# A change to a kernel

A Trainium2 kernel in raw Bass. Each change is traced through the code before it is run; then its result is given, and at the end why.

## The inputs

From the reference program:

~~~python
D_MODEL = 1024
BATCH = 1
SEQ = 1024
DEPTH = 1
N_BRANCH = 4
BW = 256
EPS = 1e-6
RWKV_HEADS = 4
RWKV_HEAD = BW // RWKV_HEADS
RWKV_DECAY_LORA = 64
RWKV_A_LORA = 64
RWKV_SHIFT_WIDTH = 3 * BW + RWKV_DECAY_LORA + RWKV_A_LORA
RWKV_LN_EPS = 64e-5
HGRN_HEADS = 4
HGRN_EXPAND = BW // HGRN_HEADS
HGRN_VHEAD = BW // HGRN_HEADS
HGRN_CHUNK = 64
RET_HEADS = 4
RET_VHEAD = BW // RET_HEADS
RET_QKHEAD = RET_VHEAD // 2
RET_QK = RET_HEADS * RET_QKHEAD
RET_CHUNK = 128
ROPE_BASE = 10000.0
LRU_BLOCKS = 4
LRU_BLOCK = BW // LRU_BLOCKS
CONV_WIDTH = 4
LRU_C = 8.0
IN_SPLITS = (
    BW, BW, BW, RWKV_DECAY_LORA, RWKV_A_LORA, BW,
    BW, BW, BW, BW,
    RET_QK, RET_QK, BW, BW,
    BW, BW,
    N_BRANCH * D_MODEL,
)
IN_WIDTH = sum(IN_SPLITS)
kernel_name = "hybrid_rwkv7_hgrn2_retnet_rglru_trunk"
~~~

The reference program's inputs, by name, type and shape:

~~~text
x: float32 [1, 1024, 1024]
c: float32 [1, 1024]
norm_g: float32 [1, 1024]
w_mod: float32 [1, 1024, 3072]
b_mod: float32 [1, 3072]
w_in: float32 [1, 1024, 7552]
rwkv_mu: float32 [1, 896]
rwkv_w0: float32 [1, 256]
rwkv_w2: float32 [1, 64, 256]
rwkv_a0: float32 [1, 256]
rwkv_a2: float32 [1, 64, 256]
rwkv_kk: float32 [1, 256]
rwkv_ka: float32 [1, 256]
rwkv_rk: float32 [1, 256]
rwkv_ln_g: float32 [1, 256]
rwkv_ln_b: float32 [1, 256]
hgrn_lb: float32 [1, 256]
hgrn_norm_g: float32 [1, 256]
ret_norm_g: float32 [1, 256]
lru_conv_w: float32 [1, 4, 256]
lru_conv_b: float32 [1, 256]
lru_wa: float32 [1, 4, 64, 64]
lru_ba: float32 [1, 256]
lru_wx: float32 [1, 4, 64, 64]
lru_bx: float32 [1, 256]
lru_lam: float32 [1, 256]
w_branch: float32 [1, 4, 256, 1024]
w_out: float32 [1, 1024, 1024]
final_g: float32 [1024]
~~~

## The kernel

This version passes the check below. Parts that the changes do not touch are left out, as marked.

~~~python
from contextlib import ExitStack
import numpy as np
import concourse.bass as bass
from concourse import mybir
F32 = mybir.dt.float32
F32R = mybir.dt.float32r
ACT = mybir.ActivationFunctionType
ALU = mybir.AluOpType
P = 128
T = 1024
D = 1024
BW = 256
KT = D // P
HALF = 512
NT = T // P
C = 64
RET_SCALE = 32 ** -0.5
EPS = 1e-6
RWKV_LN_EPS = 64e-5
LEVELS = (64, 32, 16, 8, 4, 2, 1)
NLOW = 6
AR, AK, AV, AWA, AG = 0, 2, 4, 6, 7
BQ, BF, BI, BG = 9, 11, 13, 15
CQ, CK, CV, CG = 17, 18, 19, 21
DX, DG = 23, 25
MG = 27
PARAMS = (("c", 8), ("norm_g", 8), ("b_mod", 16), ("mu", 7), ("w0", 2), ("a0", 2), ("kk", 2), ("ka", 2),
          ("rk", 2), ("ln_g", 2), ("ln_b", 2), ("lb", 2), ("hgrn_g", 2), ("ret_g", 2), ("conv_w", 8),
          ("conv_b", 2), ("ba", 2), ("bx", 2), ("lam", 2), ("eps", 1), ("ln_eps", 1), ("gamma_c", 1))
TABLES = (("ident", 128), ("blockones", 128), ("perm", 128), ("xi", 128), ("zeta", 128), ("decay", 512),
          ("low", NLOW * 32), ("m_rwkv", 128), ("lev", 4 * 32), ("up1", 32), ("eye", 32), ("half", 2), ("ret_head", 4))
def columns(fields):
    at, n = {}, 0
    for name, k in fields:
        at[name] = (n, n + k)
        n += k
    return at, n
PCOL, NPAR = columns(PARAMS)
TCOL, NTAB = columns(TABLES)
PROJ = {DX: 0, DX + 1: 1, DG: 2, DG + 1: 3, AR: 8, AR + 1: 9, AK: 10, AK + 1: 11, AV: 12, AV + 1: 13, AWA: 16,
        CQ: 20, CK: 21, CG: 6, CG + 1: 7, CV: 6, CV + 1: 7, BI: 10, BI + 1: 11, BQ: 0, BQ + 1: 1, AG: 2, AG + 1: 3,
        BG: 10, BG + 1: 11}
TIME_MAJOR = {CV: (22, 0), CV + 1: (22, 1), BI: (8, 0), BI + 1: (8, 1)}
GATED = (DG, DG + 1, CG, CG + 1, AG, AG + 1, BG, BG + 1)
BULK_D = [DX, DX + 1, DG, DG + 1]
BULK_A = [AR, AR + 1, AK, AK + 1, AV, AV + 1, AWA]
BULK_C = [CQ, CK, CV, CV + 1, CG, CG + 1]
BULK_B = [BF, BF + 1, AG, AG + 1, BI, BI + 1, BQ, BQ + 1, BG, BG + 1]
FIRST = len(BULK_D)
MERGE_BRANCHES = (3, 2, 0, 1)
MERGE_TILES = [(b, m) for b in MERGE_BRANCHES for m in (4, 5, 6, 7, 2, 3, 0, 1)]
BULK = (BULK_D + BULK_A + BULK_C + [MG + 8 * b + m for b, m in MERGE_TILES[:16]] + BULK_B
        + [MG + 8 * b + m for b, m in MERGE_TILES[16:]])
BULK_AT = {ct: n for n, ct in enumerate(BULK)}
Y_SLOT = {3: 2, 2: 6, 0: 2, 1: 10}
MERGED = 16
Y_HI = {3: 0, 2: 2, 0: 0, 1: 2}
Y_LO_COUNT = {3: (2, 2), 2: (4, 4), 0: (6, 6), 1: (8, 10)}
def build(nc, ins, out_d):
    x_d, w_mod_d, w_in_d, w_branch_d, w_out_d = (ins[n] for n in ("x", "w_mod", "w_in", "w_branch", "w_out"))
    with ExitStack() as ctx:
        def sb(name, shape, dt=F32):
            return ctx.enter_context(nc.sbuf_tensor(name, shape, dt))
        def sem(name):
            return ctx.enter_context(nc.semaphore(name))
        counts = {}
        def after(s):
            counts[s.name] = counts.get(s.name, 0) + 1
            return counts[s.name]
        s_params_landed = sem("params_landed")
        s_x_landed = [sem(f"x_landed{i}") for i in range(8)]
        s_mod_acc = sem("mod_acc")
        s_w_mod_landed = [sem(f"w_mod_landed{i}") for i in range(8)]
        s_w4_ready = sem("w4_ready")
        s_hn_a_ready = sem("hn_a_ready")
        s_tables_landed = sem("tables_landed")
        s_lru_w_zero = sem("lru_w_zero")
        s_lru_w_landed = sem("lru_w_landed")
        s_w_lo_ready = sem("w_lo_ready")
        s_w_landed = [sem(f"w_landed{i}") for i in range(2)]
        s_br_done = sem("br_done")
        s_w_branch_landed = [sem(f"w_branch_landed{i}") for i in range(2)]
        s_y_ready = [sem(f"y_ready{i}") for i in range(4)]
        s_y_hi_ready = sem("y_hi_ready")
        s_y_lo_ready = sem("y_lo_ready")
        s_w_branch_ready = sem("w_branch_ready")
        s_gate_acc = sem("gate_acc")
        s_pool_step = sem("pool_step")
# ... lines 89 to 103 left out
        s_xn_turned = sem("xn_turned")
        s_ones_ready = sem("ones_ready")
        s_mod_done = sem("mod_done")
        s_mod_read = sem("mod_read")
# ... lines 108 to 166 left out
        s_cond_ready = sem("cond_ready")
# ... lines 168 to 214 left out
        slots = sb("slots", [P, 24, T])
# ... lines 216 to 223 left out
        bank = [ctx.enter_context(nc.psum_tensor(f"bank{i}", [P, HALF], F32)) for i in range(8)]
        def slot(i):
            return slots[:, i, :]
        def pair(i):
            return slots[:, i:i + 2, :]
        def pc(name, j=0):
            a = PCOL[name][0] + j
            return par[:, a:a + 1]
        def pcs(name):
            a, b = PCOL[name]
            return par[:, a:b]
        def tb(name):
            a, b = TCOL[name]
            return tab[:, a:b]
        def st(a, n):
            return stage[:, a:a + n]
        ident, blockones = tb("ident"), tb("blockones")
        cond, ssq, rs, gs, sh = (small[:, a:a + 8] for a in (0, 8, 16, 24, 32))
# ... lines 242 to 244 left out
        ones = small[:, 70:71]
        e_last = [small[:, 72 + 2 * i:74 + 2 * i] for i in range(2)]
        acc = [slot(i) for i in range(2)]
        w_mod = [slot(2 + i) for i in range(8)]
# ... lines 249 to 268 left out
        def m13(h):
            return m_all[:, h % 2, 0, h // 2, :]
        def m24(h):
            return m_all[:, h % 2, 1, h // 2, :]
        UU = st(3844, 256).rearrange("p (h t) -> p h t", h=4)
        Ud = st(4100, 128).rearrange("p (h t) -> p h t", h=4)
        Td = st(4228, 128).rearrange("p (h t) -> p h t", h=4)
        G = st(4356, 128)
# ... lines 277 to 292 left out
        OUT_W = (12, 13, 14, 15, 8, 9, 0, 1)
        def over(name, at, dt=F32):
            return nc.alloc_sbuf_tensor_at(name, [P, T], dt, offset=at)[:, :]
        row = 4 * T
        def first_w(name, s0):
            return nc.alloc_sbuf_tensor_at(name, [P, 4, 4 * P], F32R, offset=slots_at + row * s0)[:, :, :]
# ... lines 299 to 302 left out
        out_w_lo = [over(f"out_w_lo{k}", slots_at + row * s, F32R) for k, s in enumerate(OUT_W)]
        out_w_hi = [over(f"out_w_hi{k}", (stage_at if k < 4 else slots_at) + row * k, F32R) for k in range(KT)]
        gate_w = [slot(4 + i) for i in range(4)]
        ones2 = st(4 * T, P)
# ... lines 307 to 312 left out
        merged_hi = [hn_hi[:, i, :] for i in range(2)]
        merged_lo = [hn_lo[:, i, :] for i in range(2)]
        xr = [over(f"xr{i}", hn_hi_at + row * (2 + i)) for i in range(4)]
        final_g = over("final_gain", hn_hi_at + row * 6)
        fin_tmp = over("fin_tmp", hn_hi_at + row * 7)
        fin_squares = over("fin_squares", hn_lo_at + row * 2)
        block = ctx.enter_context(nc.Block())
        @block.sync
        def _(sp):
            sp.dma_start(par[:, :], ins["params"]).then_inc(s_params_landed, 16)
            for i in range(NT // 2):
                sp.dma_start(slot(MERGED + i), x_d[0, i * P:(i + 1) * P, :]).then_inc(s_x_landed[i], 16)
            for half in range(2):
                for k in range(KT):
                    if half:
                        sp.wait_ge(s_mod_acc, k + 1 if k < KT - 1 else 9)
                    src = w_mod_d[0, k * P:(k + 1) * P, 0:2 * D].rearrange("p (g c) -> p g c", g=2)
                    sp.dma_start(w_mod[k].rearrange("p (g c) -> p g c", g=2),
                                 src[:, :, half * HALF:(half + 1) * HALF]).then_inc(s_w_mod_landed[k], 16)
                if half:
                    for i in range(NT // 2, NT):
                        sp.dma_start(slot(MERGED + i), x_d[0, i * P:(i + 1) * P, :]).then_inc(s_x_landed[i], 16)
                src = w_in_d[0, half * 512:(half + 1) * 512, DX * P:(DX + 4) * P]
                sp.dma_start(w4_raw[half], src.rearrange("(k p) c -> p k c", p=P)).then_inc(s_w_landed[half], 16)
            merge = 0
            for bi, ct in enumerate(BULK):
                if bi < FIRST:
                    continue
                if bi == FIRST:
                    for src, dst in ((ins["tables"][:, P:], tab[:, P:]), (ins["wa2"], wa2[:, :]),
                                     (ins["reset64"], reset)):
                        sp.dma_start(dst, src).then_inc(s_tables_landed, 16)
                    sp.wait_ge(s_lru_w_zero, 1)
                    for g, name in enumerate(("lru_wa", "lru_wx")):
                        for q in range(4):
                            j, r = q // 2, slice(64 * (q % 2), 64 * (q % 2) + 64)
                            sp.dma_start(lru_w[r, 2 * g + j, r], ins[name][0, q, :, :]).then_inc(
                                s_lru_w_landed, 16)
                for p in range(2):
                    if bi > FIRST:
                        sp.wait_ge(s_w_lo_ready, 2 * (bi - FIRST) + p - 1)
                    else:
                        sp.wait_ge(s_w4_ready, 4 * p + 1)
                    src = w_in_d[0, p * 512:(p + 1) * 512, ct * P:(ct + 1) * P]
                    sp.dma_start(w_raw[p][:, :, :], src.rearrange("(k p) c -> p k c", p=P)).then_inc(
                        s_w_landed[p], 16)
                if ct >= MG:
                    b, m = MERGE_TILES[merge]
                    if merge >= 2:
                        sp.wait_ge(s_br_done, 2 * (merge - 1))
                    src = w_branch_d[0, b, :, m * P:(m + 1) * P]
                    sp.dma_start(w_branch[merge % 2][:, :, :], src.rearrange("(k p) c -> p k c", p=P)).then_inc(
                        s_w_branch_landed[merge % 2], 16)
                    merge += 1
        @block.gpsimd
        def _(pool):
            nc.gpsimd.memset(lru_w[:, :, :], 0.0).then_inc(s_lru_w_zero, 1)
            def split_out_w(k):
                pool.wait_ge(s_x_landed[k], 32)
                if k < 4:
                    pool.wait_ge(s_y_ready[1], 4)
                else:
                    pool.wait_ge(s_gate_acc, 8)
                nc.gpsimd.tensor_copy(out_w_hi[k], out_w_raw[k]).then_inc(s_pool_step, 1)
                pool.wait_ge(s_pool_step, after(s_pool_step))
                nc.gpsimd.tensor_tensor(out_w_lo[k], out_w_raw[k], out_w_hi[k].bitcast(F32), ALU.subtract).then_inc(s_out_w_ready, 1)
            def split_y(b, j, cols, y_hi_count):
                pool.wait_ge(s_y_hi_ready, y_hi_count)
                lo = y_lo[Y_SLOT[b]][:, j, cols]
                nc.gpsimd.tensor_tensor(lo, slot(Y_SLOT[b] + j)[:, cols], y_hi[:, Y_HI[b] + j, cols].bitcast(F32),
                                        ALU.subtract).then_inc(s_y_lo_ready, 1)
            merge = 0
            for p in range(2):
                pool.wait_ge(s_w_landed[p], 16)
                if p:
                    pool.wait_ge(s_mod_acc, 15)
                for q in range(FIRST):
                    cols = slice(q * P, (q + 1) * P)
                    nc.gpsimd.tensor_copy(w4_hi[p][:, :, cols], w4_raw[p][:, :, cols]).then_inc(s_pool_step, 1)
                    pool.wait_ge(s_pool_step, after(s_pool_step))
                    nc.gpsimd.tensor_tensor(w4_lo[p][:, :, cols], w4_raw[p][:, :, cols],
                                            w4_hi[p][:, :, cols].bitcast(F32), ALU.subtract).then_inc(s_w4_ready, 1)
            for u in range(9, 16, 2):
                o = (slice(None), u % 8, slice((u // 8) * HALF, (u // 8 + 1) * HALF))
                pool.wait_ge(s_hn_hi_ready, u + 1)
                pool.wait_ge(s_hn_f32_ready, u - 3)
                nc.gpsimd.tensor_tensor(hn_lo[o], hn_f32[u % 4], hn_hi[o].bitcast(F32), ALU.subtract).then_inc(s_hn_odd_ready, 1)
            for bi in range(FIRST, len(BULK)):
                for p in range(2):
                    pool.wait_ge(s_w_landed[p], 16 * (bi - FIRST + 2))
                    if bi > FIRST:
                        if p == 0:
                            pool.wait_ge(s_w_first_used, bi - FIRST)
                        else:
                            pool.wait_ge(s_proj_done, 2 * bi)
                    nc.gpsimd.tensor_copy(w_hi[p][:, :, :], w_raw[p][:, :, :]).then_inc(s_w_hi_ready, 1)
                    pool.wait_ge(s_w_hi_ready, after(s_w_hi_ready))
                    nc.gpsimd.tensor_tensor(w_lo[p][:, :, :], w_raw[p][:, :, :],
                                            w_hi[p][:, :, :].bitcast(F32), ALU.subtract).then_inc(s_w_lo_ready, 1)
                if BULK[bi] >= MG:
                    b, m = MERGE_TILES[merge]
                    h, z = merge % 2, merge // 2
                    pool.wait_ge(s_w_branch_landed[h], 16 * (z + 1))
                    nc.gpsimd.tensor_copy(w_branch_hi[h][:, :, :], w_branch[h][:, :, :]).then_inc(s_pool_step, 1)
                    pool.wait_ge(s_pool_step, after(s_pool_step))
                    nc.gpsimd.tensor_tensor(w_branch_lo[h][:, :, :], w_branch[h][:, :, :],
                                            w_branch_hi[h][:, :, :].bitcast(F32), ALU.subtract)\
# ... lines 420 to 423 left out
                    elif merge == 24:
                        for q in range(4):
                            split_y(b, q % 2, slice(q // 2 * HALF, (q // 2 + 1) * HALF), 7 + q)
                    merge += 1
                if bi > len(BULK) - KT:
                    split_out_w(bi - (len(BULK) - KT) - 1)
                if BULK_AT[MG + 8 * 3 + 6] <= bi < BULK_AT[MG + 8 * 3 + 6] + 2:
                    j = bi - BULK_AT[MG + 8 * 3 + 6]
                    pool.wait_ge(s_ret_norm_ready, 4 * j + 4)
                    nc.gpsimd.tensor_tensor(slot(18 + j), slot(18 + j), slot(16 + j), ALU.mult).then_inc(s_pool_step, 1)
                    pool.wait_ge(s_pool_step, after(s_pool_step))
                    nc.gpsimd.tensor_scalar(slot(18 + j), slot(18 + j), pc("ret_g", j), None, ALU.mult)\
                        .then_inc(s_pool_step, 1)
                    pool.wait_ge(s_pool_step, after(s_pool_step))
                    pool.wait_ge(s_evac, 2 * (BULK_AT[CG] + j + 1))
                    nc.gpsimd.tensor_tensor(slot(6 + j), slot(18 + j), slot(6 + j), ALU.mult).then_inc(s_y_ready[2], 1)
                    pool.wait_ge(s_y_ready[2], j + 1)
                    nc.gpsimd.tensor_copy(y_hi[:, Y_HI[2] + j, :], slot(6 + j)).then_inc(s_y_hi_ready, 1)
                    split_y(2, j, slice(0, T), 3 + j)
            split_out_w(KT - 1)
        @block.tensor
        def _(pe):
            mm = pe.matmul
            state = {"bi": FIRST, "merge": 0, "piece": 0, "turned": 0, "after_merge": False}
            def project(count):
                for _ in range(count):
# ... lines 450 to 452 left out
                    if state["after_merge"]:
                        pe.wait_ge(s_merged, 2 * state["merge"])
                        pe.wait_ge(s_evac, 2 * bi)
                        state["after_merge"] = False
                    elif bi >= 2:
                        pe.wait_ge(s_evac, 2 * bi - 2)
# ... lines 459 to 461 left out
            def turn_tile(ct):
                bi = BULK_AT[ct]
                for n in range(2):
                    pe.wait_ge(s_evac, 2 * bi + n + 1)
                    for i4 in range(4):
                        last = pe.transpose(bank[(0 if bi % 2 == 0 else 2) + n][:, i4 * P:(i4 + 1) * P],
                                            slot(PROJ[ct])[:, n * HALF + i4 * P:n * HALF + (i4 + 1) * P], ident)
                    last.then_inc(s_tm_turned, 1)
                state["turned"] += 1
            def stream(bi, ct, banks, parts=(0, 1, 2, 3), ks=(0, 1, 2, 3)):
                for p in range(2):
                    for n in range(2):
                        if 2 * p + n not in parts:
                            continue
                        if n == 0 and 0 in ks:
                            pe.wait_ge(s_w_lo_ready, 2 * (bi - FIRST) + p + 1)
                        o = bank[banks[n]][:, :]
                        for k4 in ks:
                            k = 4 * p + k4
                            for q, (h, w) in enumerate(((hn_hi, w_hi), (hn_lo, w_hi), (hn_hi, w_lo))):
                                last = mm(o, w[p][:, k4, :], h[:, k, n * HALF:(n + 1) * HALF],
                                          start=(p == 0 and k4 == 0 and q == 0), stop=(p == 1 and k4 == 3 and q == 2))
                        if 3 not in ks:
                            continue
                        if p == 1:
                            last.then_inc(s_proj_done, 1)
                        elif n == 1:
                            last.then_inc(s_w_first_used, 1)
                if 3 in parts and 3 in ks:
                    state["bi"] += 1
            def project_part(part):
                bi = state["bi"]
                if part == 0:
                    pe.wait_ge(s_evac, 2 * bi - 2)
                    if BULK[bi - 2] in TIME_MAJOR:
                        pe.wait_ge(s_tm_ready, 2 * state["turned"])
                stream(bi, BULK[bi], (0, 1) if bi % 2 == 0 else (2, 3), (part,))
            def fill(count):
                for _ in range(count):
                    merge_piece(state["piece"] % 10)
                    state["piece"] += 1
            def merge_piece(piece):
# ... lines 504 to 514 left out
                if mi:
                    pe.wait_ge(s_merged, 2 * mi - 1 + n)
                hi, lo = y_hi[:, Y_HI[b]:Y_HI[b] + 2, n * HALF:(n + 1) * HALF], y_lo[y][:, :, n * HALF:(n + 1) * HALF]
                w_h, w_l = w_branch_hi[mi % 2], w_branch_lo[mi % 2]
                for k in range(2):
                    for q, (w, h) in enumerate(((w_h, hi), (w_h, lo), (w_l, hi))):
                        last = mm(bank[2 + n][:, :], w[:, k, :], h[:, k, :], start=(k == 0 and q == 0),
                                  stop=(k == 1 and q == 2))
                last.then_inc(s_br_done, 1)
                if n == 1:
                    state["merge"] += 1
                    state["after_merge"] = True
            def turn_x(u):
                n, k = u // 8, u % 8
                if 4 <= u < 8:
                    pe.wait_ge(s_hn_a_ready, u - 3)
                elif u >= 8:
                    pe.wait_ge(s_hn_f32_ready, u - 7)
                    pe.wait_ge(s_hn_hi_ready, u - 3)
                if u == 8:
                    pe.wait_ge(s_xn_ready, 8)
                for i4 in range(4):
                    last = pe.transpose(bank[4 + u % 4][:, i4 * P:(i4 + 1) * P],
                                        slot(MERGED + 4 * n + i4)[:, k * P:(k + 1) * P], ident)
                last.then_inc(s_xn_turned, 1)
            def modulation(half, o):
                for m in range(8):
                    if m % 4 == 0:
                        pe.wait_ge(s_mod_acc, 9 * half + 8 + m // 4)
                    last = mm(o[:, m:m + 1], acc[half][:, m * P:(m + 1) * P], ones, start=True, stop=True)
                last.then_inc(s_mod_done, 1)
            def hn_tile(u):
                if u < 8:
                    pe.wait_ge(s_hn_even_ready, u + 1)
                elif u % 2 == 0:
                    pe.wait_ge(s_hn_even_ready, 8 + (u - 8) // 2 + 1)
                else:
                    pe.wait_ge(s_hn_odd_ready, (u - 9) // 2 + 1)
            def first_products(n, k, q):
                p, k4 = k // 4, k % 4
                cols = slice(q * P, (q + 1) * P)
                for z, (h, w) in enumerate(((hn_hi, w4_hi), (hn_lo, w4_hi), (hn_hi, w4_lo))):
                    last = mm(bank[q][:, :], w[p][:, k4, cols], h[:, k, n * HALF:(n + 1) * HALF],
                              start=(k == 0 and z == 0), stop=(k == KT - 1 and z == 2))
                if k == KT - 1:
                    last.then_inc(s_proj_done, 1)
            def warm(count):
                for _ in range(count):
                    mm(bank[0][:, 0:P], ident, ident, start=True, stop=True)
            pe.wait_ge(s_ident_landed, 16)
            pe.wait_ge(s_x_rms, 1)
            warm(20)
            pe.wait_ge(s_xn_ready, 4)
            for u in range(4):
                turn_x(u)
            pe.wait_ge(s_ones_ready, 1)
            modulation(0, bank[3])
            warm(10)
            for k in range(2):
                hn_tile(k)
                for q in range(2):
                    if k == 0:
                        pe.wait_ge(s_w4_ready, q + 1)
                    first_products(0, k, q)
            pe.wait_ge(s_w4_ready, 3)
            for k in range(2):
                first_products(0, k, 2)
            for k in range(2, 4):
                hn_tile(k)
                for q in range(3):
                    first_products(0, k, q)
            for u in range(4, 7):
                turn_x(u)
            pe.wait_ge(s_mod_read, 2)
            pe.wait_ge(s_w4_ready, 4)
            for k in range(4):
                first_products(0, k, 3)
            pe.wait_ge(s_hn_a_ready, 4)
            modulation(1, bank[7])
            pe.wait_ge(s_mod_read, 5)
            turn_x(7)
            for k in range(4, 8):
                hn_tile(k)
                for q in range(2):
                    if k == 4:
                        pe.wait_ge(s_w4_ready, 4 + q + 1)
                    first_products(0, k, q)
            pe.wait_ge(s_w4_ready, 7)
            for k in range(4, 8):
                first_products(0, k, 2)
            for u in range(8, 12):
                turn_x(u)
            pe.wait_ge(s_w4_ready, 8)
            for k in range(4, 8):
# ... lines 609 to 623 left out
            for j in range(2):
                pe.wait_ge(s_conv_ready, j + 1)
                for g in range(2):
                    for n in range(2):
# ... lines 628 to 630 left out
                        if j:
                            pe.wait_ge(s_gates_ready, 2 * g + n + 1)
                        mm(bank[q][:, :], lru_w[:, 2 * g + j, :], slot(4 + j)[:, n * HALF:(n + 1) * HALF],
                           start=True, stop=True).then_inc(s_gates_done, 1)
            project(8)
            project_part(0)
            pe.wait_ge(s_a_tanh, 1)
            for j in range(2):
                for g in range(2):
                    for n in range(2):
# ... lines 641 to 645 left out
                        mm(bank[4 + 2 * g + n][:, :], wa2[r, j * P:(j + 1) * P],
                           slot(16)[r, n * HALF:(n + 1) * HALF], start=True, stop=True).then_inc(s_gates_done, 1)
                project_part(1 + j)
            project_part(3)
            def head_sums(src, turn):
                for j in range(2):
                    pe.wait_ge(s_squares, 2 * turn + j + 1)
                    for n in range(2):
                        mm(bank[4 + 2 * j + n][:, :], blockones,
                           slot(src + j)[:, n * HALF:(n + 1) * HALF], start=True, stop=True).then_inc(s_head_sums, 1)
            pe.wait_ge(s_gates_ready, 16)
            for q in range(2):
                pe.wait_ge(s_evac, 2 * (BULK_AT[CQ + q] + 1))
                for n in range(2):
                    mm(bank[4 + 2 * q + n][:, :], tb("perm"), slot(20 + q)[:, n * HALF:(n + 1) * HALF],
                       start=True, stop=True).then_inc(s_rot_done, 1)
            project(1)
# ... lines 663 to 677 left out
            def ret_scores(i):
                pe.wait_ge(s_ret_q_ready, i + 1)
                if i >= 2:
                    pe.wait_ge(s_ret_p_ready, i - 1)
                mm(bank[5 + i % 2][:, :], slot(21)[:, i * P:(i + 1) * P], ret_q[i % 2], start=True, stop=True).then_inc(s_ret_s_done, 1)
# ... lines 683 to 706 left out
            def turn(o, src):
                return pe.transpose(o, src, ident)
# ... lines 709 to 741 left out
            def each(f):
                for h in range(4):
                    for c in range(2):
                        last = f(h, slice(64 * c, 64 * c + 64), c)
                return last
            def blocks32(f):
                for h in range(4):
                    for q in range(4):
                        last = f(h, slice(32 * q, 32 * q + 32), slice(32 * (q % 2), 32 * (q % 2) + 32),
                                 slice(32 * h, 32 * h + 32), (32 * q, 32 * q))
                return last
# ... lines 753 to 925 left out
            for n in range(2):
                mm(bank[4 + n][:, :], ones2, slot(3)[:, n * HALF:(n + 1) * HALF], start=True, stop=True).then_inc(s_gate_done, 1)
            fill(10)
            def out_products(tt, n, ks):
                for k in ks:
                    for q, (m, w) in enumerate(((merged_hi, out_w_hi), (merged_lo, out_w_hi), (merged_hi, out_w_lo))):
                        last = mm(bank[(2 * tt + n) % 8][:, :], m[tt % 2][:, k * P:(k + 1) * P],
                                  w[k][:, n * HALF:(n + 1) * HALF], start=(k == 2 and q == 0),
                                  stop=(k == 1 and q == 2))
                return last
            pe.wait_ge(s_out_w_ready, KT)
            pe.wait_ge(s_gate_read, 2)
            pe.wait_ge(s_merged, 62)
            pe.wait_ge(s_merged_lo_ready, 1)
            for n in range(2):
                out_products(0, n, range(2, KT))
            pe.wait_ge(s_merged_lo_ready, 2)
            for n in range(2):
# ... lines 944 to 952 left out
        def _(act):
            act.dma_start(ident, ins["tables"][:, 0:P]).then_inc(s_ident_landed, 16)
            def halves(n):
                return slice(n * HALF, (n + 1) * HALF)
            act.wait_ge(s_params_landed, 16)
            nc.scalar.activation(cond, pcs("c"), ACT.Silu).then_inc(s_cond_ready, 1)
            act.wait_ge(s_cond_ready, after(s_cond_ready))
            def squares_of_x(n):
                for i in range(4 * n, 4 * n + 4):
                    act.wait_ge(s_x_landed[i], 16)
                    nc.scalar.activation(scratch, slot(MERGED + i), ACT.Square, accum_out=ssq[:, i:i + 1])\
                        .then_inc(s_squares_step, 1)
                    act.wait_ge(s_squares_step, after(s_squares_step))
                half = slice(4 * n, 4 * n + 4)
                nc.scalar.activation(rs[:, half], ssq[:, half], ACT.Sqrt, scale=1.0 / D, bias=pc("eps"))\
                    .then_inc(s_x_rms, 1)
                act.wait_ge(s_x_rms, after(s_x_rms))
            def normalise_x(n):
                act.wait_ge(s_rs_ready, n + 1)
                for i in range(4 * n, 4 * n + 4):
                    nc.scalar.activation(slot(MERGED + i), slot(MERGED + i), ACT.Copy, scale=rs[:, i:i + 1])\
                        .then_inc(s_xn_ready, 1)
                    act.wait_ge(s_xn_ready, after(s_xn_ready))
            squares_of_x(0)
            normalise_x(0)
            def scaled(o, u):
                act.wait_ge(s_xn_turned, u + 1)
                return nc.scalar.activation(o, bank[4 + u % 4][:, :], ACT.Identity, scale=gs[:, u % 8:u % 8 + 1],
                                            bias=sh[:, u % 8:u % 8 + 1])
            def first_evac(q):
                n, ct = q // FIRST, BULK[q % FIRST]
                act.wait_ge(s_proj_done, q + 1)
                nc.scalar.activation(slot(PROJ[ct])[:, halves(n)], bank[q % FIRST][:, :],
                                     ACT.Silu if ct in GATED else ACT.Copy).then_inc(s_evac, 1)
                act.wait_ge(s_evac, after(s_evac))
            act.wait_ge(s_mod_read, 3)
            for u in range(4):
                scaled(hn_f32[u], u).then_inc(s_hn_a_ready, 1)
                act.wait_ge(s_hn_a_ready, after(s_hn_a_ready))
                nc.scalar.activation(hn_hi[:, u, halves(0)], hn_f32[u], ACT.Copy).then_inc(s_hn_hi_ready, 1)
                act.wait_ge(s_hn_hi_ready, after(s_hn_hi_ready))
            squares_of_x(1)
            act.wait_ge(s_mod_read, 6)
            for u in range(4, 8):
                scaled(hn_hi[:, u, halves(0)], u).then_inc(s_hn_hi_ready, 1)
                act.wait_ge(s_hn_hi_ready, after(s_hn_hi_ready))
            normalise_x(1)
            act.wait_ge(s_mod_done, 2)
            first_evac(0)
            first_evac(1)
            for u in range(8, 16):
                scaled(hn_hi[:, u % 8, halves(1)], u).then_inc(s_hn_hi_ready, 1)
                act.wait_ge(s_hn_hi_ready, after(s_hn_hi_ready))
                if u in (9, 11):
                    first_evac(2 + (u - 9) // 2)
            act.wait_ge(s_params_ready, 1)
            nc.scalar.activation(sc2, sc1, ACT.Exp, scale=-1.0).then_inc(s_params_exp, 1)
            act.wait_ge(s_params_exp, after(s_params_exp))
            act.wait_ge(s_params_ready, 2)
            nc.scalar.activation(lball, sc4, ACT.Exp).then_inc(s_params_exp, 1)
            act.wait_ge(s_params_exp, after(s_params_exp))
            state = {"bi": FIRST, "merge": 0}
# ... lines 1015 to 1030 left out
            def evac_turned(ct, turned):
                bi = BULK_AT[ct]
                s0, j = TIME_MAJOR[ct]
                dst = pair(s0).rearrange("p a t -> p (a t)").rearrange("p (i c) -> p i c", i=NT)
                for n in range(2):
                    act.wait_ge(s_tm_turned, 2 * turned + n + 1)
                    nc.scalar.activation(dst[:, 4 * n:4 * n + 4, j * P:(j + 1) * P],
                                         bank[(0 if bi % 2 == 0 else 2) + n][:, :].rearrange("p (i c) -> p i c", c=P),
                                         ACT.Copy).then_inc(s_tm_ready, 1)
                    act.wait_ge(s_tm_ready, after(s_tm_ready))
            def merge_gate():
                bi, mi = state["bi"], state["merge"]
                for n in range(2):
                    act.wait_ge(s_proj_done, 2 * bi + n + 1)
                    if mi:
                        act.wait_ge(s_merged, 2 * (mi - 1) + n + 1)
                    nc.scalar.activation(sig[n], bank[n][:, :], ACT.Sigmoid).then_inc(s_evac, 1)
                    act.wait_ge(s_evac, after(s_evac))
                state["bi"] += 1
                state["merge"] += 1
# ... lines 1051 to 1074 left out
            evac(1)
            def cast_y(b, j, cols):
                nc.scalar.activation(y_hi[:, Y_HI[b] + j, cols], slot(Y_SLOT[b] + j)[:, cols], ACT.Copy)\
                    .then_inc(s_y_hi_ready, 1)
# ... lines 1079 to 1121 left out
            def squares(src, tmp):
                for j in range(2):
                    nc.scalar.activation(slot(tmp + j), slot(src + j), ACT.Square).then_inc(s_squares, 1)
                    act.wait_ge(s_squares, after(s_squares))
            def roots(tmp, turn, scale, eps):
                for j in range(2):
                    act.wait_ge(s_head_sums, 4 * turn + 2 * j + 2)
                    for n in range(2):
                        nc.scalar.activation(slot(tmp + j)[:, halves(n)], bank[4 + 2 * j + n][:, :],
                                             ACT.Sqrt, scale=scale, bias=pc(eps)).then_inc(s_roots, 1)
                        act.wait_ge(s_roots, after(s_roots))
# ... lines 1133 to 1150 left out
            for i in range(NT):
# ... lines 1152 to 1161 left out
                for b in range(2):
                    nc.scalar.activation(UU[:, :, 32 * b:32 * b + 32], Ud, ACT.Copy,
                                         scale=tb("half")[:, b:b + 1]).then_inc(s_a_uu_ready, 1)
                    act.wait_ge(s_a_uu_ready, after(s_a_uu_ready))
                act.wait_ge(s_a_p_done, i + 1)
# ... lines 1167 to 1265 left out
            for q in range(4):
                act.wait_ge(s_y_ready[1], q + 1)
                cast_y(1, q % 2, halves(q // 2))
            for k in range(KT):
                if k >= 4:
                    act.wait_ge(s_gate_acc, k - 3)
                    merge_gate()
                act.dma_start(gate_w[k % 4], w_mod_d[0, k * P:(k + 1) * P, 2 * D:3 * D]).then_inc(
                    s_w_mod_landed[k % 4], 16)
                act.dma_start(out_w_raw[k], w_out_d[0, k * P:(k + 1) * P, :]).then_inc(s_x_landed[k], 16)
            act.dma_start(slot(2), ins["b_gate"].partition_broadcast(P)).then_inc(s_b_gate_landed, 16)
            for _ in range(4):
                merge_gate()
            act.dma_start(xr[0], x_d[0, 0:P, :]).then_inc(s_xr_landed[0], 16)
            act.dma_start(final_g, ins["final_g"].partition_broadcast(P)).then_inc(s_final_g_landed, 16)
            def split_merged(tt, ks=slice(0, KT)):
                if tt >= 2:
                    act.wait_ge(s_out_done, 2 * (tt - 1))
                nc.scalar.activation(merged_hi[tt % 2].rearrange("p (k t) -> p k t", t=P)[:, ks, :],
                                     slots[:, MERGED + ks.start:MERGED + ks.stop, tt * P:(tt + 1) * P], ACT.Copy)\
                    .then_inc(s_merged_hi_ready, 1)
                act.wait_ge(s_merged_hi_ready, after(s_merged_hi_ready))
            act.wait_ge(s_proj_done, 2 * len(BULK))
            split_merged(0, slice(2, KT))
            act.wait_ge(s_merged, 63)
            split_merged(0, slice(0, 2))
            split_merged(1)
            for i in range(1, 4):
                act.dma_start(xr[i], x_d[0, i * P:(i + 1) * P, :]).then_inc(s_xr_landed[i], 16)
            for tt in range(NT):
                if tt + 2 < NT:
# ... lines 1297 to 1306 left out
                if tt + 4 < NT:
                    act.wait_ge(s_stored[tt % 4], 16)
                    act.dma_start(xr[tt % 4], x_d[0, (tt + 4) * P:(tt + 5) * P, :]).then_inc(
                        s_xr_landed[tt % 4], 16)
            for i in range(4):
                act.wait_ge(s_stored[i], 32)
        @block.vector
        def _(dve):
            def halves(n):
                return slice(n * HALF, (n + 1) * HALF)
            MUL, ADD, SUB, MAX = ALU.mult, ALU.add, ALU.subtract, ALU.max
            nc.vector.memset(ones, 1.0).then_inc(s_ones_ready, 1)
            dve.wait_ge(s_ones_ready, after(s_ones_ready))
            dve.wait_ge(s_params_landed, 16)
            lam = pcs("lam")
            nc.vector.tensor_scalar(sc3, lam, -1.0, None, MUL).then_inc(s_vector_step, 1)
            dve.wait_ge(s_vector_step, after(s_vector_step))
            nc.vector.tensor_tensor(sc1, lam, sc3, MAX).then_inc(s_params_ready, 1)
            dve.wait_ge(s_params_ready, after(s_params_ready))
            lb = pcs("lb")
            nc.vector.tensor_tensor(sc4, lb, lb, SUB).then_inc(s_params_ready, 1)
            dve.wait_ge(s_params_ready, after(s_params_ready))
            dve.wait_ge(s_cond_ready, 1)
            def accumulate(half, k):
                dve.wait_ge(s_w_mod_landed[k], 16 * (half + 1))
                if k == 0:
                    nc.vector.tensor_scalar(acc[half], w_mod[0], cond[:, 0:1], None, MUL).then_inc(s_mod_acc, 1)
                    dve.wait_ge(s_mod_acc, after(s_mod_acc))
                    return
                for cols in ((slice(0, HALF), slice(HALF, T)) if k == KT - 1 else (slice(0, T),)):
                    nc.vector.scalar_tensor_tensor(out=acc[half][:, cols], in0=w_mod[k][:, cols],
                                                   scalar=cond[:, k:k + 1], in1=acc[half][:, cols], op0=MUL,
                                                   op1=ADD).then_inc(s_mod_acc, 1)
                    dve.wait_ge(s_mod_acc, after(s_mod_acc))
            def gains(half, o):
                b_mod, ks = pcs("b_mod"), slice(4 * half, 4 * half + 4)
                dve.wait_ge(s_mod_done, half + 1)
                nc.vector.tensor_tensor(sh[:, ks], o[:, 0:4], b_mod[:, ks], ADD).then_inc(s_mod_read, 1)
                dve.wait_ge(s_mod_read, after(s_mod_read))
                nc.vector.scalar_tensor_tensor(out=gs[:, ks], in0=o[:, 4:8], scalar=1.0,
                                               in1=b_mod[:, 8 + 4 * half:12 + 4 * half], op0=ADD, op1=ADD)\
                    .then_inc(s_mod_read, 1)
                dve.wait_ge(s_mod_read, after(s_mod_read))
                nc.vector.tensor_tensor(gs[:, ks], gs[:, ks], pcs("norm_g")[:, ks], MUL).then_inc(s_mod_read, 1)
                dve.wait_ge(s_mod_read, after(s_mod_read))
            def scaled(u):
                dve.wait_ge(s_hn_hi_ready, u + 1)
                if u >= 12 and u % 2:
                    dve.wait_ge(s_hn_odd_ready, (u - 13) // 2 + 1)
                nc.vector.tensor_scalar(hn_f32[u % 4], bank[4 + u % 4][:, :], gs[:, u % 8:u % 8 + 1],
                                        sh[:, u % 8:u % 8 + 1], MUL, ADD).then_inc(s_hn_f32_ready, 1)
                dve.wait_ge(s_hn_f32_ready, after(s_hn_f32_ready))
            def remainder(u):
                if u < 4:
                    dve.wait_ge(s_hn_hi_ready, u + 1)
                o = (slice(None), u % 8, halves(u // 8))
                nc.vector.tensor_tensor(hn_lo[o], hn_f32[u % 4], hn_hi[o].bitcast(F32), SUB)\
                    .then_inc(s_hn_even_ready, 1)
                dve.wait_ge(s_hn_even_ready, after(s_hn_even_ready))
            def root_inverse(half):
                ks = slice(4 * half, 4 * half + 4)
                dve.wait_ge(s_x_rms, half + 1)
                nc.vector.reciprocal(rs[:, ks], rs[:, ks]).then_inc(s_rs_ready, 1)
                dve.wait_ge(s_rs_ready, after(s_rs_ready))
            for k in range(KT):
                accumulate(0, k)
                if k == 2:
                    root_inverse(0)
            gains(0, bank[3])
            for k in range(KT):
                accumulate(1, k)
                if k < 4:
                    remainder(k)
            gains(1, bank[7])
            for u in range(4, 8):
                scaled(u)
                remainder(u)
                if u == 4:
                    root_inverse(1)
            for u in range(8, 17):
                if u < 16:
                    scaled(u)
                if u % 2 == 1:
                    remainder(u - 1)
            dve.wait_ge(s_params_exp, 1)
            nc.vector.tensor_scalar(sc1, sc2, 2.0, None, ADD).then_inc(s_vector_step, 1)
            dve.wait_ge(s_vector_step, after(s_vector_step))
            nc.vector.reciprocal(sc1, sc1).then_inc(s_vector_step, 1)
            dve.wait_ge(s_vector_step, after(s_vector_step))
            nc.vector.tensor_tensor(sc1, sc1, sc2, MUL).then_inc(s_vector_step, 1)
            dve.wait_ge(s_vector_step, after(s_vector_step))
            nc.vector.tensor_tensor(sc2, sc1, sc1, MUL).then_inc(s_vector_step, 1)
            dve.wait_ge(s_vector_step, after(s_vector_step))
            dve.wait_ge(s_params_exp, 2)
# ... lines 1401 to 1502 left out
            def by_chunk(ap):
                return ap.rearrange("p (i t) -> p i t", t=P)
            def over_chunks(name):
                return tb(name).unsqueeze(1).to_broadcast([P, NT, P])
# ... lines 1507 to 1515 left out
            def ret_mask_q(i):
                q_all = slot(20)[:, i * P:(i + 1) * P].unsqueeze(1).to_broadcast([P, 4, P])
                if i >= 2:
                    dve.wait_ge(s_ret_s_done, i - 1)
                nc.vector.tensor_tensor(ret_q[i % 2], q_all, heads.to_broadcast([P, 4, P]), MUL)\
                    .then_inc(s_ret_q_ready, 1)
                dve.wait_ge(s_ret_q_ready, after(s_ret_q_ready))
# ... lines 1523 to 1556 left out
            def normed(o, tmp, turn, gain, g, final):
                for j in range(2):
                    dve.wait_ge(s_roots, 4 * turn + 2 * j + 2)
                    nc.vector.reciprocal(slot(tmp + j), slot(tmp + j)).then_inc(s_vector_step, 1)
                    dve.wait_ge(s_vector_step, after(s_vector_step))
                    nc.vector.tensor_tensor(slot(o + j), slot(o + j), slot(tmp + j), MUL).then_inc(s_vector_step, 1)
                    dve.wait_ge(s_vector_step, after(s_vector_step))
                    nc.vector.scalar_tensor_tensor(out=slot(g + j), in0=slot(o + j), scalar=pc(gain, j),
                                                   in1=slot(g + j), op0=MUL, op1=MUL).then_inc(final, 1)
                    dve.wait_ge(final, after(final))
# ... lines 1567 to 1588 left out
            def merge():
                merge_half(0)
                merge_half(1)
# ... lines 1592 to 1595 left out
                def four(s):
                    return pair(s)[:, :, tsl].rearrange("p j (c t) -> p j c t", t=C)
                def jc(ap):
                    return ap.rearrange("p (j c) t -> p j c t", c=2)
# ... lines 1600 to 1624 left out
                def heads_of(ap, par):
                    return ap.rearrange("p (j o) t -> p j o t", o=2)[:, :, par, :]
                def small_table(ap, n):
                    return ap.unsqueeze(1).to_broadcast([P, n, 32])
# ... lines 1629 to 1824 left out
            for k in range(KT):
                if k >= 4:
                    merge()
                dve.wait_ge(s_w_mod_landed[k % 4], 32 + 16 * (k // 4 + 1))
                if k == 0:
                    nc.vector.tensor_scalar(slot(3), gate_w[0], cond[:, 0:1], None, MUL).then_inc(s_gate_acc, 1)
                    dve.wait_ge(s_gate_acc, after(s_gate_acc))
                else:
# ... lines 1833 to 1839 left out
            for n in range(2):
# ... lines 1841 to 1843 left out
                dve.wait_ge(s_gate_read, after(s_gate_read))
            def split_merged(tt, ks=slice(0, KT)):
                dve.wait_ge(s_merged_hi_ready, after(s_merged_lo_ready))
                tt_hi = merged_hi[tt % 2].rearrange("p (k t) -> p k t", t=P)[:, ks, :]
                nc.vector.tensor_tensor(merged_lo[tt % 2].rearrange("p (k t) -> p k t", t=P)[:, ks, :],
                                        slots[:, MERGED + ks.start:MERGED + ks.stop, tt * P:(tt + 1) * P],
                                        tt_hi.bitcast(F32), SUB).then_inc(s_merged_lo_ready, 1)
                dve.wait_ge(s_merged_lo_ready, counts[s_merged_lo_ready.name])
# ... lines 1852 to 1876 left out
TAB_DMAS = 48
# ... lines 1878 to 1898 left out
    ks, qs = p[:, None] % 32, np.arange(32)[None]
# ... lines 1900 to 1916 left out
def kernel(**inputs):
# ... lines 1918 to 1920 left out
    consts = shape_tables()
    def cols(v):
        return v.reshape(-1, P).T
    fields = {
# ... lines 1925 to 1941 left out
    ins = {n[3:]: nc.dram_tensor(n, v.shape, F32, kind="ExternalInput").ap() for n, v in arrays.items()}
    out = nc.dram_tensor("out", (1, T, D), F32, kind="ExternalOutput").ap()
# ... lines 1944 to 1947 left out
~~~

## The check

Each version is built for the chip and then run in the instruction-level simulator with its race detector on. The run must end, and the outputs must be finite and agree with the reference within bounds. A version can fail by a data race, a semaphore race, a deadlock, NaN or inf, wrong values, a read of memory that it has not written, or a refusal by the build. The simulator fills memory that was never written with NaN and refuses most reads of bytes that still belong to an earlier tile.

## Change 1, to the kernel above

~~~diff
--- before.py
+++ after.py
@@ -47,6 +47,7 @@
 BULK_C = [CQ, CK, CV, CV + 1, CG, CG + 1]
 BULK_B = [BF, BF + 1, AG, AG + 1, BI, BI + 1, BQ, BQ + 1, BG, BG + 1]
 FIRST = len(BULK_D)
+MOD_DVE = (6, 5)
 MERGE_BRANCHES = (3, 2, 0, 1)
 MERGE_TILES = [(b, m) for b in MERGE_BRANCHES for m in (4, 5, 6, 7, 2, 3, 0, 1)]
 BULK = (BULK_D + BULK_A + BULK_C + [MG + 8 * b + m for b, m in MERGE_TILES[:16]] + BULK_B
@@ -70,6 +71,7 @@
         s_params_landed = sem("params_landed")
         s_x_landed = [sem(f"x_landed{i}") for i in range(8)]
         s_mod_acc = sem("mod_acc")
+        s_mod_pieces = sem("mod_pieces")
         s_w_mod_landed = [sem(f"w_mod_landed{i}") for i in range(8)]
         s_w4_ready = sem("w4_ready")
         s_hn_a_ready = sem("hn_a_ready")
@@ -325,15 +327,17 @@
             for half in range(2):
                 for k in range(KT):
                     if half:
-                        sp.wait_ge(s_mod_acc, k + 1 if k < KT - 1 else 9)
+                        if k < MOD_DVE[0]:
+                            sp.wait_ge(s_mod_acc, k + 1 if k < MOD_DVE[0] - 1 else MOD_DVE[0] + 1)
+                        else:
+                            sp.wait_ge(s_mod_pieces, 1)
                     src = w_mod_d[0, k * P:(k + 1) * P, 0:2 * D].rearrange("p (g c) -> p g c", g=2)
                     sp.dma_start(w_mod[k].rearrange("p (g c) -> p g c", g=2),
                                  src[:, :, half * HALF:(half + 1) * HALF]).then_inc(s_w_mod_landed[k], 16)
-                if half:
-                    for i in range(NT // 2, NT):
-                        sp.dma_start(slot(MERGED + i), x_d[0, i * P:(i + 1) * P, :]).then_inc(s_x_landed[i], 16)
                 src = w_in_d[0, half * 512:(half + 1) * 512, DX * P:(DX + 4) * P]
                 sp.dma_start(w4_raw[half], src.rearrange("(k p) c -> p k c", p=P)).then_inc(s_w_landed[half], 16)
+            for i in range(NT // 2, NT):
+                sp.dma_start(slot(MERGED + i), x_d[0, i * P:(i + 1) * P, :]).then_inc(s_x_landed[i], 16)
             merge = 0
             for bi, ct in enumerate(BULK):
                 if bi < FIRST:
@@ -385,7 +389,8 @@
             for p in range(2):
                 pool.wait_ge(s_w_landed[p], 16)
                 if p:
-                    pool.wait_ge(s_mod_acc, 15)
+                    pool.wait_ge(s_mod_acc, MOD_DVE[0] + MOD_DVE[1] + 2)
+                    pool.wait_ge(s_mod_pieces, 2)
                 for q in range(FIRST):
                     cols = slice(q * P, (q + 1) * P)
                     nc.gpsimd.tensor_copy(w4_hi[p][:, :, cols], w4_raw[p][:, :, cols]).then_inc(s_pool_step, 1)
@@ -537,11 +542,20 @@
                     last = pe.transpose(bank[4 + u % 4][:, i4 * P:(i4 + 1) * P],
                                         slot(MERGED + 4 * n + i4)[:, k * P:(k + 1) * P], ident)
                 last.then_inc(s_xn_turned, 1)
+            def modulation_pieces(half, o):
+                ks = range(MOD_DVE[half], KT)
+                for k in ks:
+                    pe.wait_ge(s_w_mod_landed[k], 16 * (half + 1))
+                    for m in range(8):
+                        last = mm(o[:, m:m + 1], w_mod[k][:, m * P:(m + 1) * P], cond[:, k:k + 1],
+                                  start=(k == ks[0] and m == 0), stop=False, skip_group_check=True)
+                last.then_inc(s_mod_pieces, 1)
             def modulation(half, o):
                 for m in range(8):
                     if m % 4 == 0:
-                        pe.wait_ge(s_mod_acc, 9 * half + 8 + m // 4)
-                    last = mm(o[:, m:m + 1], acc[half][:, m * P:(m + 1) * P], ones, start=True, stop=True)
+                        pe.wait_ge(s_mod_acc, (MOD_DVE[0] + 1) * half + MOD_DVE[half] + m // 4)
+                    last = mm(o[:, m:m + 1], acc[half][:, m * P:(m + 1) * P], ones, start=False, stop=True,
+                              skip_group_check=True)
                 last.then_inc(s_mod_done, 1)
             def hn_tile(u):
                 if u < 8:
@@ -563,13 +577,15 @@
                     mm(bank[0][:, 0:P], ident, ident, start=True, stop=True)
             pe.wait_ge(s_ident_landed, 16)
             pe.wait_ge(s_x_rms, 1)
-            warm(20)
+            warm(16)
+            pe.wait_ge(s_cond_ready, 1)
+            modulation_pieces(0, bank[3])
+            pe.wait_ge(s_ones_ready, 1)
+            modulation(0, bank[3])
             pe.wait_ge(s_xn_ready, 4)
             for u in range(4):
                 turn_x(u)
-            pe.wait_ge(s_ones_ready, 1)
-            modulation(0, bank[3])
-            warm(10)
+            warm(8)
             for k in range(2):
                 hn_tile(k)
                 for q in range(2):
@@ -590,6 +606,7 @@
             for k in range(4):
                 first_products(0, k, 3)
             pe.wait_ge(s_hn_a_ready, 4)
+            modulation_pieces(1, bank[7])
             modulation(1, bank[7])
             pe.wait_ge(s_mod_read, 5)
             turn_x(7)
@@ -991,11 +1008,11 @@
                 act.wait_ge(s_hn_a_ready, after(s_hn_a_ready))
                 nc.scalar.activation(hn_hi[:, u, halves(0)], hn_f32[u], ACT.Copy).then_inc(s_hn_hi_ready, 1)
                 act.wait_ge(s_hn_hi_ready, after(s_hn_hi_ready))
-            squares_of_x(1)
             act.wait_ge(s_mod_read, 6)
             for u in range(4, 8):
                 scaled(hn_hi[:, u, halves(0)], u).then_inc(s_hn_hi_ready, 1)
                 act.wait_ge(s_hn_hi_ready, after(s_hn_hi_ready))
+            squares_of_x(1)
             normalise_x(1)
             act.wait_ge(s_mod_done, 2)
             first_evac(0)
@@ -1333,7 +1350,7 @@
                     nc.vector.tensor_scalar(acc[half], w_mod[0], cond[:, 0:1], None, MUL).then_inc(s_mod_acc, 1)
                     dve.wait_ge(s_mod_acc, after(s_mod_acc))
                     return
-                for cols in ((slice(0, HALF), slice(HALF, T)) if k == KT - 1 else (slice(0, T),)):
+                for cols in ((slice(0, HALF), slice(HALF, T)) if k == MOD_DVE[half] - 1 else (slice(0, T),)):
                     nc.vector.scalar_tensor_tensor(out=acc[half][:, cols], in0=w_mod[k][:, cols],
                                                    scalar=cond[:, k:k + 1], in1=acc[half][:, cols], op0=MUL,
                                                    op1=ADD).then_inc(s_mod_acc, 1)
@@ -1368,12 +1385,12 @@
                 dve.wait_ge(s_x_rms, half + 1)
                 nc.vector.reciprocal(rs[:, ks], rs[:, ks]).then_inc(s_rs_ready, 1)
                 dve.wait_ge(s_rs_ready, after(s_rs_ready))
-            for k in range(KT):
+            for k in range(MOD_DVE[0]):
                 accumulate(0, k)
                 if k == 2:
                     root_inverse(0)
             gains(0, bank[3])
-            for k in range(KT):
+            for k in range(MOD_DVE[1]):
                 accumulate(1, k)
                 if k < 4:
                     remainder(k)
@@ -1381,8 +1398,7 @@
             for u in range(4, 8):
                 scaled(u)
                 remainder(u)
-                if u == 4:
-                    root_inverse(1)
+            root_inverse(1)
             for u in range(8, 17):
                 if u < 16:
                     scaled(u)
~~~

### Trace

1. Hunks in order.
   - `MOD_DVE = (6, 5)` and a semaphore `s_mod_pieces` are added.
   - SP's half-1 waits change, and the `x` loads 4..7 into slots 20..23 move after `w4_raw[1]`.
   - Pool's p=1 wait becomes `s_mod_acc` 13 plus `s_mod_pieces` 2.
   - PE gains `modulation_pieces`, which reads `w_mod[k]` and `cond` and writes columns 0..7 of bank 3 or 7. `modulation` now accumulates with `start=False`.
   - PE start order and warm counts change (bank 0). `modulation_pieces(1, bank[7])` is inserted before `modulation(1, bank[7])`.
   - ACT's `squares_of_x(1)` moves after its `scaled` 4..7.
   - DVE's split point, its two accumulate loops and `root_inverse(1)` change.

2. `s_mod_acc` counted by hand. Half 0: k=0..4 give 1..5; k=5 is `MOD_DVE[0] - 1`, so two column pieces give 6 and 7. Half 1: k=0..3 give 8..11, and k=4 gives 12 and 13. `modulation(0)` waits for 6 at m=0 and 7 at m=4, exactly the two halves of `acc[0]`. `modulation(1)` waits for 7+5=12 and then 13. Pool waits for 6+5+2=13, the last value. All agree.

3. Are `w_mod` slots reloaded too early? SP half 1 waits for 1..5 for k=0..4, 7 for k=5, and `s_mod_pieces` 1 for k=6 and 7. DVE no longer reads `w_mod[6]` or `w_mod[7]` in half 0; PE does, and `last.then_inc(s_mod_pieces, 1)` sits on the last of 16 matmuls. Matmuls complete in program order, as the Trainium skill's TensorE page states, so one increment covers all the reads.

4. Loads for the new reader: PE waits `s_w_mod_landed[k], 16 * (half + 1)`, so 16 for k=6,7 and 32 for k=5,6,7. Can both DMAs on one semaphore be in flight? The second DMA for k=6,7 needs `s_mod_pieces` 1, after PE met 16; for k=5 it needs `s_mod_acc` 7, after DVE met 16. Each 32 is therefore complete and unambiguous. For `s_mod_pieces`, the increment to 2 needs `landed[7]` at 32, issued after SP's last wait for 1. No ambiguous wait remains.

5. PSUM written bits. In half 0, k=6 m=0 has start=True and clears the bits of all of bank 3 over four quadrants (M=128). Columns 1..7 at k=6 find clear bits and overwrite; k=7 adds; `modulation` adds `acc` times `ones`. Does a second start clear the sums? `start=(k == ks[0] and m == 0)` fires once per call, and `modulation` has none. Under the Trainium skill's PSUM rule, a single `first_mm` per bank with disjoint columns is sound. Bank 7 still has bits set by `turn_x(3)`, and the one start at k=5 clears them too. No other matmul comes between pieces and modulation in either half. Summing k=0..5 plus 6,7, and k=0..4 plus 5..7, covers each product once.

6. Operand check: lhsT is a [128,128] fp32 slice of a slot, rhs is `cond[:, k:k+1]`, and the output is [128,1] fp32 in one bank. This is the same form as the `acc` by `ones` matmul. `cond` is written by ACT's Silu, and PE waits `s_cond_ready` 1 before the first read. `ones` is covered by `s_ones_ready`. Whether `skip_group_check` is an accepted keyword is not visible in the printed lines; it reads as the builder's own switch for groups of this form.

7. Bank sharing. Bank 3: DVE's `gains(0)` waits for `s_mod_done` 1; PE's q=3 products wait for `s_mod_read` 2, after both PSUM reads. Bank 7: ACT's `scaled` at u=3 finishes before `s_hn_a_ready` 4, which PE waits for before the pieces; `turn_x(7)` waits for `s_mod_read` 5, after both of `gains(1)`'s PSUM reads. `warm(8)` uses bank 0 ahead of its first product on the same engine.

8. Pool's p=1 writes of `w4_hi[1]` and `w4_lo[1]` overlay some slots; their aliases are in left-out lines. The old threshold 15 left DVE's k=6 and 7 unfinished, while 13 plus pieces 2 means every `w_mod` read has ended. Later ACT writes through `first_evac` to slots 0..3 wait for `s_mod_done` 2 and `s_proj_done`, behind PE's reads of `acc` and DVE's reads.

9. Deadlock around the start: PE waits for `s_x_rms` 1 (ACT), `s_cond_ready`, loads 6 and 7 (no SP wait in half 0), then `s_mod_acc` 6 and 7. DVE does `root_inverse(0)` at k=2, needing only `s_x_rms` 1. `gains(0)` then frees ACT's `s_mod_read` 3, and the four `turn_x` calls precede ACT's `scaled` 0..3. PE's `turn_x(4..6)` need `s_hn_a_ready` 1..3. The pieces of half 1 need SP loads that depend on values already reached. Pool's p=1 needs pieces 2, and PE asks for `s_w4_ready` 5 only after that. No cycle.

10. Moved `squares_of_x(1)`: ACT first needs `s_mod_read` 6 and `s_xn_turned` 5..8, none of which needs `s_x_rms` 2. DVE finishes `scaled` and `remainder` for u=4..7 on `s_hn_hi_ready` 5..8, then `root_inverse(1)` waits for `s_x_rms` 2, which ACT raises after its `scaled`. ACT's `normalise_x(1)` waits for `s_rs_ready` 2, then PE's `turn_x(8)` for `s_xn_ready` 8. PE's `hn_tile(4..7)` needs remainders that precede `root_inverse(1)`. The chain is straight.

11. Does the later write of `scratch` hit a new neighbour? Its address is left out. In the old order it was unordered against DVE's `remainder(0..3)` reads of `hn_f32` and Pool's p=1 splits, so an overlap there would already have raced. New concurrency includes DVE's writes of `hn_lo` for u=4..7 and `hn_f32`. `hn_f32` is excluded by that argument; an overlay on `hn_lo` cannot be excluded from the printed lines, and remains a residual risk.

12. `x` loads 4..7: slots 20..23 have no printed earlier user, and SP's later issue only delays them. `squares_of_x(1)` waits `s_x_landed[i], 16`. The later reuse waits for 32, still two DMAs per semaphore.

13. Weighing: counts, reloads, written bits, banks and the wait graph all close. The riskiest new access is the accumulation of eight columns of bank 3 or 7 under one start, closed by `start=(k == ks[0] and m == 0)` together with `start=False` in `modulation`. What stays open is the unseen address of `scratch` and the keyword. The forecast is a pass.

Verdict before the run: it passes the check (chance of passing: 86 in 100).

### Result

The version passed the check. It also gave the right result on a Trainium2 chip.

## Why change 1 passed

A near version failed with a data race:

~~~text
RaceCondition: Single-core race (core 0)
READ(slots) without proper synchronization with prior op WRITE(slots) that updates w_mod_landed5 to 32, but this READ only waited on w_mod_landed5 >= 16. The prior op is SDMA packets on HWDGE queue of SP (qSPDynamicHW) engines 0,1,2,3,4,5,6,7,8,9,10,11,12,13,14,15 (#19 on engine 0).
Prior Instruction I-111 :  SP DMACopy wait:S[mod_acc]>=6 out=[dt.float32@slots_set+7168:[[24576, 128], [512, 2], [1, 512]]] in=[dt.float32@in_w_mod_set+1966592:[[3072, 128], [1024, 2], [1, 512]]] queue=qSPDynamicHW mode=Copy oob_is_err=True cce_op=AluOpType.bypass single_packet=False ant_dge_precooked=True  update:S[w_mod_landed5]+=16
[cut]
~~~

From that version to this one:

~~~diff
--- before.py
+++ after.py
@@ -329,5 +329,5 @@
                     if half:
                         if k < MOD_DVE[0]:
-                            sp.wait_ge(s_mod_acc, k + 1)
+                            sp.wait_ge(s_mod_acc, k + 1 if k < MOD_DVE[0] - 1 else MOD_DVE[0] + 1)
                         else:
                             sp.wait_ge(s_mod_pieces, 1)
@@ -390,5 +390,5 @@
                 pool.wait_ge(s_w_landed[p], 16)
                 if p:
-                    pool.wait_ge(s_mod_acc, MOD_DVE[0] + 1 + min(MOD_DVE[1], 6))
+                    pool.wait_ge(s_mod_acc, MOD_DVE[0] + MOD_DVE[1] + 2)
                     pool.wait_ge(s_mod_pieces, 2)
                 for q in range(FIRST):
~~~

The easiest place to break is the reload of `w_mod[5]`. In half 0, k=5 is `MOD_DVE[0] - 1`, so `accumulate` reads slot 7 in two column pieces that raise `s_mod_acc` to 6 and then 7. SP's half-1 load overwrites that slot, so it must wait for 7. The line `k + 1 if k < MOD_DVE[0] - 1 else MOD_DVE[0] + 1` gives 7 at k=5.

The near version's `sp.wait_ge(s_mod_acc, k + 1)` gave 6. Its message shows that DMA with `wait:S[mod_acc]>=6`, output offset 7168 (7 × 1024, slot 7) and `w_mod_landed5` updated to 32. The racing read had waited only for 16. The printed part of the message does not name the reader, but in the printed code only DVE's `accumulate(0, 5)` reads slot 7 after a wait for 16 on that semaphore. A count of 6 covers its first piece, so the racing read is its second piece, columns 512 to 1023.

The rule comes from the code and the message: a count reached by the first of two reads does not free the buffer. The second hunk applies the same rule to Pool: its wait was 6 + 1 + 5 = 12, the first piece of half 1's k=4, and is now 13. The printed message does not concern that wait.

For k=6 and 7 the readers are PE's matmuls. `s_mod_pieces` rises on the last one, and the Trainium skill's TensorE page states that matmuls complete in program order. The PSUM sum holds because each call has one start and `modulation` uses `start=False`.

The trace in hindsight. The forecast was right. Step 3 decided it, with the count in step 2: 6 and 7 for k=5, and an SP wait of 7. Step 4 covers the reader's side, where 32 cannot be posted before DVE or PE has met 16. Step 13 ranks the PSUM accumulation as riskiest, while the near version broke at the reload that step 3 had already closed. Step 6 left `skip_group_check` open and step 11 the address of `scratch`, both on lines not printed; the pass settles that the build accepts the keyword and that the race detector found no overlap in this run. Step 8 also rested on unseen aliases of the `w4` buffers.

To carry over. When a change moves the point at which a last read is split into two increments, recount the wait of every DMA that reloads that buffer, so that it covers the second piece.
